# A change to a kernel

A Trainium2 kernel in Tile for eight cores. Each change is traced through the code before it is run; then its result is given, and at the end why.

## The inputs

From the reference program:

~~~python
D_MODEL = 1024
BATCH = 1
SEQ = 512
DEPTH = 2
GRID_W = 64
CTX_LEN = 256
EPS = 1e-6
RET_HEADS = 4
RET_DK = 64
RET_DV = 128
RET_CHUNK = 128
RET_DECAY_EXP = (5.0, 7.0, 9.0, 11.0)
RET_ROPE_BASE = 10000.0
POOL_GROUPS = 4
POOL_GW = 128
POOL_WINDOWS = (2, 4, 8, 16)
ATT_HEADS = 8
ATT_KV_HEADS = 2
ATT_HD = 64
ATT_WINDOW = 128
ATT_BLOCK = 128
ROPE_BASE = 10000.0
MLP_HIDDEN = 4 * D_MODEL
N_BRANCH = 3
RET_QK_W = RET_HEADS * RET_DK
RET_V_W = RET_HEADS * RET_DV
ATT_Q_W = ATT_HEADS * ATT_HD
ATT_KV_W = ATT_KV_HEADS * ATT_HD
POOL_W = POOL_GROUPS * POOL_GW
CTX_SIDE_SIZES = (RET_QK_W, RET_V_W, ATT_KV_W, ATT_KV_W)
QUERY_SIDE_SIZES = (RET_QK_W, RET_V_W, ATT_Q_W, POOL_W, N_BRANCH * D_MODEL)
IN_SIZES = CTX_SIDE_SIZES + QUERY_SIDE_SIZES
CTX_SIDE_COLS = sum(CTX_SIDE_SIZES)
IN_COLS = sum(IN_SIZES)
kernel_name = 'hybrid_retention_pool_swa_dit_block'
F32 = jnp.float32
_drawn_inputs = setup_float32
def setup_float32(seed: int = 0) -> dict:
    key = jax.random.key(0)
    ks = jax.random.split(key, 21)
    def nrm(k, shape, fan_in):
        return jax.random.normal(k, shape, F32) * fan_in ** -0.5
    def near_one(k, shape):
        return 1.0 + 0.02 * jax.random.normal(k, shape, F32)
    return {
        'x': jax.random.normal(ks[0], (BATCH, SEQ, D_MODEL), F32),
        'c': jax.random.normal(ks[1], (BATCH, D_MODEL), F32),
        'ctx': jax.random.normal(ks[2], (BATCH, CTX_LEN, D_MODEL), F32),
        'c_ctx': jax.random.normal(ks[3], (D_MODEL,), F32),
        'norm1_w': near_one(ks[4], (DEPTH, D_MODEL)),
        'norm2_w': near_one(ks[5], (DEPTH, D_MODEL)),
        'ada_w': nrm(ks[6], (DEPTH, D_MODEL, 6 * D_MODEL), D_MODEL),
        'ada_b': 0.02 * jax.random.normal(ks[7], (DEPTH, 6 * D_MODEL), F32),
        'w_in': nrm(ks[8], (DEPTH, D_MODEL, IN_COLS), D_MODEL),
        'ret_decay': jnp.asarray(RET_DECAY_EXP, F32)[None, None, :]
                     + 0.1 * jax.random.normal(ks[9], (DEPTH, 2, RET_HEADS), F32),
        'pool_w': nrm(ks[10], (DEPTH, POOL_GROUPS, POOL_GW, POOL_GW), POOL_GW),
        'pool_scale': near_one(ks[11], (DEPTH, POOL_W)),
        'q_norm_w': near_one(ks[12], (DEPTH, ATT_HD)),
        'k_norm_w': near_one(ks[13], (DEPTH, ATT_HD)),
        'attn_sink': 0.5 * jax.random.normal(ks[14], (DEPTH, ATT_HEADS), F32),
        'w_ret_out': nrm(ks[15], (DEPTH, RET_V_W, D_MODEL), RET_V_W),
        'w_pool_out': nrm(ks[16], (DEPTH, POOL_W, D_MODEL), POOL_W),
        'w_attn_out': nrm(ks[17], (DEPTH, ATT_Q_W, D_MODEL), ATT_Q_W),
        'w_out': nrm(ks[18], (DEPTH, D_MODEL, D_MODEL), D_MODEL),
        'w_mlp1': nrm(ks[19], (DEPTH, D_MODEL, MLP_HIDDEN), D_MODEL),
        'w_mlp2': nrm(ks[20], (DEPTH, MLP_HIDDEN, D_MODEL), MLP_HIDDEN),
    }
def setup_float32(seed=0):
    import zlib
    import numpy as np
    out = dict(_drawn_inputs(seed))
    spreads = {}
    factors = {'norm1_w': 3.853,
     'pool_scale': 7.291,
     'q_norm_w': 8.0,
     'k_norm_w': 8.0,
     'attn_sink': 8.0,
     'norm2_w': 8.0}
    for name, (base, spread) in spreads.items():
        noise = np.random.default_rng([zlib.crc32(name.encode()), seed]).standard_normal(out[name].shape)
        drawn = base * np.exp(spread * noise) if base else spread * noise
        out[name] = __import__('jax').numpy.asarray(drawn.astype(out[name].dtype))
    for name, factor in factors.items():
        out[name] = (out[name] * factor).astype(out[name].dtype)
    return out
def setup_inputs():
    return {k: jnp.asarray(v).astype(jnp.bfloat16) for k, v in setup_float32(0).items()}
~~~

## The kernel

This version passes the check below. Parts that the changes do not touch are left out, as marked.

~~~python
import math
import ml_dtypes
import numpy as np
from concourse import mybir
import concourse.bass as bass
BF = mybir.dt.bfloat16
F32 = mybir.dt.float32
I32 = mybir.dt.int32
AF = mybir.ActivationFunctionType
ALU = mybir.AluOpType
AX = mybir.AxisListType
G8 = [list(range(8))]
# ... lines 13 to 35 left out
def pool_tables():
    out = np.zeros((4, 128, 5, 128), np.float32)
    L = 512
    for gi, w in enumerate((2, 4, 8, 16)):
        full = np.zeros((L, L))
        for t in range(L):
            lo, hi = max(t - w // 2, 0), min(t + w // 2, L)
            full[lo:hi, t] = 1.0 / (hi - lo)
        full -= np.eye(L)
        out[gi, :, 0] = full[0:128, 0:128]
        out[gi, :, 1] = full[128:256, 128:256]
        out[gi, :, 2] = full[384:512, 384:512]
# ... lines 48 to 53 stand in the diff
        self.clock = 0.0
# ... lines 55 to 62 stand in the diff
        self.sig[name] = self.now() + lat
    def matmul(self, out, lhsT, rhs, start, stop):
        n = 1
        for d in rhs.shape[1:]:
            n *= d
        half = out.shape[0] <= 64 or lhsT.shape[0] <= 64
        self.cost += max(n, 48) / 1950.0 * (0.5 if half else 1.0)
        return self.pe.matmul(out, lhsT, rhs, start=start, stop=stop)
# ... lines 71 to 80 stand in the diff
            c = [(r, t) for r, t in c if r is not None]
# ... lines 82 to 88 stand in the diff
            self.cost = 0.0
# ... lines 90 to 105 stand in the diff
    pid = nc.partition_id()
    head = pid // 2
    kvh = pid // 4
    W = 32
    with tc.sbuf_pool(name="wp", bufs=1) as WP, tc.sbuf_pool(name="cp", bufs=1) as CP, \
            tc.sbuf_pool(name="ap", bufs=1) as AP_, tc.psum_pool(name="pp", bufs=4) as PP:
        def pbig(dt=F32, shape=None):
            return PP.tile(shape or [128, 512], dt, name="pb", tag="pb", bufs=4)
        def pwide():
            return PP.tile([128, 1024], F32, name="pw", tag="pw", bufs=2)
        SHARE = {"U": "UH", "H": "UH", "ms0": "z0", "t1": "z0", "ms1": "z1", "t2": "z1", "md0": "z2",
                 "acc": "z2", "md1": "pr", "fa": "UH", "mt": "tm1", "tg": "ys", "rt": "yt", "xb": "u", "x96": "BR1c",
                 "rs1": "qk", "sq3": "z0c", "sv": "z1c", "sr": "z1a", "st": "z1b", "h3": "pra", "u3": "prb"}
        def act(shape, dt, name, s="", bufs=1):
            return AP_.tile(shape, dt, name=name + s, tag=SHARE.get(name, name) + s, bufs=bufs)
        def const(shape, dt, name, tag=None):
            return CP.tile(shape, dt, name=name, tag=tag or name)
        V, S, GP = nc.vector, nc.scalar, nc.gpsimd
        PE = SC = Sched(nc.tensor)
        inflight = []
        def bulk(dst, src):
            d = nc.sync.dma_start(out=dst, in_=src)
# ... lines 128 to 130 left out
            inflight.append(d)
# ... lines 132 to 142 left out
        def load_ada(l):
            t = WP.tile([128, 8, 768], BF, name="ada", tag="ada")
# ... lines 145 to 164 left out
        def load_pool(l):
            pw = WP.tile([128, 4, 128], BF, name="pwt", tag="pwt")
            wpo = WP.tile([128, 4, 128], BF, name="wpo", tag="wpo")
            bulk(pw[:], ins["pool_w"][l].rearrange("g c d -> c g d"))
            bulk(wpo[:], ins["w_pool_out"][l].rearrange("(g d) n -> d g n", d=128))
            return pw, wpo
# ... lines 171 to 183 left out
            w1 = WP.tile([128, 8, 512], BF, name="w1", tag="w1")
# ... lines 185 to 191 left out
        WT = [load_tok(0)]
        rdec = const([128, 4], BF, "rdec")
        nc.scalar.dma_start(out=rdec[:], in_=ins["ret_decay"].rearrange("l d h -> (l d h)").partition_broadcast(128))
        snk = const([128, 2], BF, "snk")
        nc.scalar.dma_start(out=snk[:], in_=ins["attn_sink"].rearrange("l h -> (l h)").partition_broadcast(128))
# ... lines 197 to 203 left out
        WG = [load_gate(0)]
# ... lines 205 to 211 left out
        def late_loads():
            WM.append(load_mlp(0))
            ADA.append(load_ada(1))
            WPL.append(load_pool(1))
            WT.append(load_tok(1))
            WG.append(load_gate(1))
# ... lines 218 to 224 stand in the diff
        V.memset(identf[:], 1.0)
        GP.affine_select(identf[:], identf[:], pattern=[[-1, 128]], compare_op=ALU.is_equal, fill=0.0, base=0, channel_multiplier=1)
        V.tensor_copy(ident[:], identf[:])
        ones = const([128, 128], BF, "ones")
        V.memset(ones[:], 1.0)
        bd = const([128, 128], BF, "bd")
# ... lines 231 to 237 left out
        GP.affine_select(maskp[:], maskp[:], pattern=[[1, 128]], compare_op=ALU.is_ge, fill=-1e30, base=0, channel_multiplier=-1)
        GP.affine_select(maskn[:], maskn[:], pattern=[[-1, 128]], compare_op=ALU.is_ge, fill=-1e30, base=0, channel_multiplier=1)
# ... lines 240 to 242 left out
        GP.iota(dl, pattern=[[1, 896]], base=-384, channel_multiplier=-1, allow_small_or_imprecise_dtypes=True)
        GP.memset(dz, math.log(0.125))
        GP.affine_select(dz, dz, pattern=[[1, 896]], compare_op=ALU.not_equal, fill=math.log(0.25), base=-384, channel_multiplier=-1)
        pt = pbig(BF, [128, 8, 96])
        for k in range(8):
            PE.transpose(pt[:, k, :], x96[:, k * 128:(k + 1) * 128], ident[0:96, 0:96])
# ... lines 249 to 252 left out
        PE.transpose(ptr[:], rows[:], ident[0:68, 0:68])
# ... lines 254 to 256 left out
        psc = vec[:, 48:56].rearrange("p (l g) -> p l g", l=2)
        adab = vec[:, 56:68].rearrange("p (l j) -> p l j", l=2)
        th = const([128, 2, 8], F32, "th")
        craw = vec[:, 32:48].rearrange("p (c k) -> p c k", c=2)
        S.activation(th[:], craw, AF.Tanh, scale=0.5)
        V.scalar_tensor_tensor(th[:], th[:], 1.0, craw, op0=ALU.add, op1=ALU.mult)
# ... lines 263 to 274 stand in the diff
                cc.wait_inc(cc.sems[0], inc, acquire=[dst[:]])
        def a2a(dst, src, stream):
            with tc.collective(replica_groups=G8, shared_outs=[dst[:]], sems=1, stream=stream) as cc:
                inc = cc.remote_dma_broadcast_einops(dst[:], src, remote_sem=cc.sems[0], rearrange="R p S f -> S p R f")
                cc.wait_inc(cc.sems[0], inc, acquire=[dst[:]])
        MOD = {}
        def mods(l):
            ps = pbig(F32, [128, 6, 2])
            for j in range(6):
                for k in range(8):
                    PE.matmul(ps[:, j, :], ADA[l][:, k, j * 128:(j + 1) * 128], csil[:, k, :], start=(k == 0), stop=(k == 7))
            mine = const([128, 6, 2], F32, f"modm{l}")
            V.tensor_tensor(mine[:], ps[:], adab[:, l, :].unsqueeze(2).to_broadcast([128, 6, 2]), op=ALU.add)
# ... lines 288 to 290 left out
            A = const([128, 2, 2, 8], F32, f"A{l}")
            B = const([128, 2, 2, 8], F32, f"B{l}")
            Gt = const([128, 2, 2, 8], F32, f"G{l}")
            for c in range(2):
                V.scalar_tensor_tensor(A[:, c], mv[:, c, 1:6:3, :], 1.0, nw[:, :, l, :], op0=ALU.add, op1=ALU.mult)
# ... lines 296 to 301 left out
        def newton(v, w, tmp):
            wi = w.bitcast(I32)
            V.tensor_scalar(wi, v.bitcast(I32), 1, None, op0=ALU.logical_shift_right)
            V.tensor_scalar(wi, wi, -1.0, float(0x5F3759DF), op0=ALU.mult, op1=ALU.add)
            for _ in range(2):
                V.tensor_tensor(tmp, w, w, op=ALU.mult)
                V.scalar_tensor_tensor(tmp, tmp, -0.5, v, op0=ALU.mult, op1=ALU.mult)
                V.scalar_tensor_tensor(w, tmp, 1.5, w, op0=ALU.add, op1=ALU.mult)
# ... lines 310 to 321 stand in the diff
            h = act([128, 8, W], F32, "lnh", s)
            u = act([128, 8, W], BF, "u", s)
            V.tensor_tensor(h[:], X, r[:].unsqueeze(1).to_broadcast([128, 8, W]), op=ALU.mult)
            if (l, s) not in MOD:
                yield "mods%d" % l
            A, B, _ = MOD[l, s]
            V.tensor_tensor(h[:], h[:], A[:, w, :].unsqueeze(2).to_broadcast([128, 8, W]), op=ALU.mult)
            V.tensor_tensor(u[:], h[:], B[:, w, :].unsqueeze(2).to_broadcast([128, 8, W]), op=ALU.add)
            U = act([128, 8, 8 * W], BF, "U" if w == 0 else "H", s)
            if w == 0:
                gather(U, u[:], "u" + s, "R p k t -> S p k R t", U[:].rearrange("p k (r t) -> p k r t", r=8))
                UU[l, s, w] = U[:]
            else:
                gather(U, u[:].rearrange("p k t -> p (k t)"), "h" + s)
                UU[l, s, w] = U[:].rearrange("p r (k t) -> p r k t", k=8)
            SC.signal(f"U{l}{s}{w}", 6.5)
        def start():
            sq = act([128, 3, 8, W], BF, "sq3")
            S.activation(sq[:].rearrange("p s k t -> p (s k t)"), XTall[:].rearrange("p s k t -> p (s k t)"), AF.Square)
            ps = pbig(F32, [128, 3, W])
            for k in range(8):
                PE.matmul(ps[:], ones[:], sq[:, :, k, :], start=(k == 0), stop=(k == 7))
            v, r, tm = (act([128, 3, W], F32, nm) for nm in ("sv", "sr", "st"))
            V.tensor_scalar(v[:], ps[:], 1.0 / 1024, EPS, op0=ALU.mult, op1=ALU.add)
            newton(v[:], r[:], tm[:])
            h = act([128, 3, 8, W], F32, "h3")
            V.tensor_tensor(h[:], XTall[:], r[:].unsqueeze(2).to_broadcast([128, 3, 8, W]), op=ALU.mult)
            rope_table(0)
            mods(0)
            u = act([128, 3, 8, W], BF, "u3")
            for i, s in enumerate("cab"):
                A, B, _ = MOD[0, s]
                V.tensor_tensor(h[:, i], h[:, i], A[:, 0, :].unsqueeze(2).to_broadcast([128, 8, W]), op=ALU.mult)
                V.tensor_tensor(u[:, i], h[:, i], B[:, 0, :].unsqueeze(2).to_broadcast([128, 8, W]), op=ALU.add)
                U = act([128, 8, 8 * W], BF, "U", s)
# ... lines 357 to 366 stand in the diff
            D = const([128, 896], BF, f"D{l}")
            Dc = const([128, 640], BF, f"Dc{l}")
            tf, tb = scr1[:, 0], scr1[:, 1]
            bb = const([128, 3], F32, f"bb{l}")
            V.tensor_scalar(tf, dl, 0.0, lf, op0=ALU.max, op1=ALU.mult)
            V.tensor_scalar(bb[:, 2:3], lb, -1.0, None, op0=ALU.mult)
# ... lines 373 to 384 stand in the diff
            wcat = const([128, 2, 2, 64], BF, f"wcat{l}")
            V.memset(wcat[:], 1.0)
            V.tensor_copy(wcat[:, :, 1, :], qkw[:, l])
            cw = const([128, 4, 2, 2, 64], BF, f"cw{l}")
            sw = const([128, 4, 2, 2, 64], BF, f"sw{l}")
            for a in range(2):
                for hf in range(2):
                    V.tensor_copy(cw[:, :, a, 0, 32 * hf:32 * hf + 32], ropet[:, :, 0:32])
                    V.tensor_scalar(sw[:, :, a, 0, 32 * hf:32 * hf + 32], ropet[:, :, 32:64], -1.0 if hf == 0 else 1.0, None, op0=ALU.mult)
                    for blk in range(2):
                        o = 32 * blk + 16 * hf
                        o2 = 32 * blk + 16 * (1 - hf)
                        cs = ropet[:, :, 64 + 16 * blk:80 + 16 * blk]
                        sn = ropet[:, :, 96 + 16 * blk:112 + 16 * blk]
                        V.tensor_tensor(cw[:, :, a, 1, o:o + 16], cs, wcat[:, a, 1, o:o + 16].unsqueeze(1).to_broadcast([128, 4, 16]), op=ALU.mult)
                        V.scalar_tensor_tensor(sw[:, :, a, 1, o:o + 16], sn, -1.0 if hf == 0 else 1.0,
                                               wcat[:, a, 1, o2:o2 + 16].unsqueeze(1).to_broadcast([128, 4, 16]), op0=ALU.mult, op1=ALU.mult)
            TB[l] = dict(wcat=wcat[:].rearrange("p a h d -> p (a h d)"),
# ... lines 403 to 421 stand in the diff
            SC.signal(f"wpf{l}", 1.5)
        C0 = {"c": 0, "a": 0, "b": 2}
        QK, VT, BRB, SG, TGT, BRG, YT, HID, MD = {}, {}, {}, {}, {}, {}, {}, {}, {}
        def proj_tok(s, l, full, rope):
            yield f"U{l}{s}0"
            U, wt, T = UU[l, s, 0], WT[l], TB[l]
            c0, c1 = (0, 512) if full else (128, 448)
            a0 = 0 if full else 1
            z = act([128, 2, 256], BF, "z", s)
            vt = act([128, 2, 256], BF, "vt", s)
# ... lines 432 to 446 stand in the diff
            zz = z[:].rearrange("p c (a h d) -> p c a h d", a=2, h=2)
            qk = act([128, 2, 256], BF, "qk", s)
            for ch in range(2):
                for a in range(a0, 2):
                    V.tensor_scalar(zz[:, ch, a, 1, :], zz[:, ch, a, 1, :], r[:, ch, a:a + 1], None, op0=ALU.mult)
            if rope:
# ... lines 453 to 464 left out
                    V.tensor_tensor(oa[:, :, :, 16 * hf:16 * hf + 16], za[:, :, :, 16 - 16 * hf:32 - 16 * hf],
                                    sa[:, :, :, 16 * hf:16 * hf + 16], op=ALU.mult)
                V.tensor_tensor(t1[:], z[:], cw, op=ALU.mult)
                V.tensor_tensor(qk[:], t1[:], t2[:], op=ALU.add)
            else:
# ... lines 470 to 494 stand in the diff
            SC.signal(f"sg{l}{s}", 0.6)
        def proj_gate(s, l):
            yield f"U{l}{s}0"
            U, wg = UU[l, s, 0], WG[l]
# ... lines 499 to 510 stand in the diff
            BRG[l, s, b] = BR
            SC.signal(f"br{l}{s}{b}", 3.2)
        def tile_br(s, l):
            if (l, s) not in BRB:
                BRB[l, s] = act([128, 3, 128], BF, "br", s)
            return BRB[l, s]
# ... lines 517 to 524 stand in the diff
                src = [(ch, 0 if ch == 0 else (2 if ch == n - 1 else 1))]
                if ch > 0:
                    src.append((ch - 1, 3))
                if ch < n - 1:
                    src.append((ch + 1, 4))
                for i, (c2, m) in enumerate(src):
# ... lines 531 to 536 stand in the diff
            q0 = 128 * C0[s]
            T = TB[l]
            if s == "c":
                js = [("c", c, T["D"][:, 384 - 128 * c:640 - 128 * c]) for c in range(2)]
            else:
                js = [("c", c, T["Dc"][:, q0 + 128 - 128 * c:q0 + 384 - 128 * c]) for c in range(2)]
                for t in ("ab" if s == "a" else "ba"):
                    for c2 in range(2):
                        c = 2 * (t == "b") + c2
                        js.append((t, c2, T["D"][:, q0 + 384 - 128 * c:q0 + 640 - 128 * c]))
            pr = act([128, len(js), 256], BF, "pr", s)
            yield (f"kv{l}{s}", f"kv{l}c")
# ... lines 549 to 574 stand in the diff
            V.tensor_tensor(ro[:], ro[:], SG[l, s][:], op=ALU.mult)
            br = tile_br(s, l)
            V.tensor_tensor(br[:, 0, :], ro[:], r[:], op=ALU.mult)
            branch_gather(s, l, 0, br)
            SC.signal(f"br{l}{s}0", 5.5)
        def att_half(s, l, hf):
            ch = C0[s] + hf
            need = {"c", s}
            vs = [("c", c) for c in range(2)]
            lo = 0
            if s != "c":
# ... lines 586 to 593 stand in the diff
            for i, (t, c2) in enumerate(vs[2:]):
                o = 256 + 128 * i
                c = lo + i
                m = maskp if c < ch else (maskn if c > ch else None)
                PE.matmul(sp[:, o:o + 128], q, QK[l, t][64:128, 1, c2 * 128:(c2 + 1) * 128], start=True, stop=(m is None))
                if m is not None:
# ... lines 600 to 624 stand in the diff
                branch_gather(s, l, 2, br)
        def merge(s, l):
            wr, wa = WB[l]
            T = TB[l]
            ys = act([128, 8, W], BF, "ys", s)
            acc = act([128, 256], F32, "acc", s)
# ... lines 631 to 637 stand in the diff
                for r in range(8):
# ... lines 639 to 644 stand in the diff
                    V.tensor_tensor(acc[:], acc[:], t0[:], op=ALU.add)
                elif i == 2:
                    V.tensor_tensor(ys[:].rearrange("p s w -> p (s w)"), acc[:], t0[:], op=ALU.add)
            yt = act([128, 8, W], BF, "yt", s)
            a2a(yt, ys[:], "y" + s)
# ... lines 650 to 687 stand in the diff
                        S.copy(o, i_)
                    else:
                        V.tensor_copy(o, i_)
# ... lines 691 to 701 stand in the diff
                dst = MD[l, s, pc]
# ... lines 703 to 708 stand in the diff
                V.tensor_tensor(XT[s][:, msl, :], XT[s][:, msl, :], tmp[:, msl, :], op=ALU.add)
            yield from then(s)
# ... lines 711 to 721 stand in the diff
            gather(fa, fo[:], "h" + s)
            o = C0[s] * 128
            for g in range(4):
                eng = nc.sync if g % 2 == 0 else nc.scalar
                eng.dma_start(out=out[0, o:o + 256, 256 * g:256 * g + 256].rearrange("(r t) f -> t r f", t=32), in_=fa[32 * g:32 * g + 32])
        start()
# ... lines 728 to 766 stand in the diff
~~~

## The check

Each version is built for the chip and then run in the instruction-level simulator with its race detector on. The run must end, and the outputs must be finite and agree with the reference within bounds. A version can fail by a data race, a semaphore race, a deadlock, NaN or inf, wrong values, a read of memory that it has not written, or a refusal by the build. The simulator fills memory that was never written with NaN and refuses most reads of bytes that still belong to an earlier tile. Tile gives a tile its slot at its first write; tiles of one tag take their slots in the order in which the code first writes them, while other ready work may be reordered; a deadlock over slots is found when the kernel is built. The race detector takes semaphore waits and drains, with what follows from them, as order. Queue order serves between TensorE's matmuls and transposes, except in the row-tile case below; on another engine it does not order a compute instruction's write after an earlier compute instruction's read, whatever the distance. It also counts as data races, when nothing orders them, two engines on one PSUM bank and 32-partition quadrant, reads included; two matmuls from different row tiles of one tiling mode into one bank and quadrant; and two Pool instructions in which different Q7 cores both read or both write the same 16 partitions, the cores being counted from each operand's start partition. A wait on an engine's compute instruction covers its earlier compute instructions. Most reads of SBUF or PSUM bytes last written under another tensor's name are refused, padding included.

## Change 1, to the kernel above

~~~diff
--- before.py
+++ after.py
@@ -48,6 +48,7 @@
         out[gi, :, 3] = full[128:256, 256:384]
         out[gi, :, 4] = full[256:384, 128:256]
     return out.astype(ml_dtypes.bfloat16)
+EVAC = object()
 class Sched:
     def __init__(self, pe):
         self.pe = pe
@@ -55,8 +56,9 @@
         self.cost = 0.0
         self.threads = []
         self.sig = {}
+        self.free = {"pb": 4, "pw": 2}
     def add(self, prio, gen):
-        self.threads.append([prio, len(self.threads), gen, 0.0, ()])
+        self.threads.append([prio, len(self.threads), gen, 0.0, (), False])
     def now(self):
         return self.clock + self.cost
     def signal(self, name, lat=0.0):
@@ -71,10 +73,15 @@
     def transpose(self, out, in_, ident):
         self.cost += 0.066
         return self.pe.transpose(out, in_, ident)
+    def take(self, what):
+        assert self.free[what] > 0
+        self.free[what] -= 1
+    def give(self, what):
+        self.free[what] += 1
     def ready(self, t):
-        if any(w not in self.sig for w in t[4]):
+        if any((self.free[w[1:]] <= 0) if w[0] == "@" else (w not in self.sig) for w in t[4]):
             return None
-        return max([t[3]] + [self.sig[w] for w in t[4]])
+        return max([t[3]] + [self.sig[w] for w in t[4] if w[0] != "@"])
     def run(self):
         while self.threads:
             c = [(self.ready(t), t) for t in self.threads]
@@ -82,7 +89,7 @@
             assert c, [(t[0], t[4]) for t in self.threads]
             now = [t for r, t in c if r <= self.clock]
             if now:
-                t = min(now, key=lambda t: (t[0], t[1]))
+                t = min(now, key=lambda t: (not t[5], t[0], t[1]))
             else:
                 r, t = min(c, key=lambda x: (x[0], x[1][0], x[1][1]))
                 self.clock = r
@@ -90,16 +97,22 @@
             try:
                 y = next(t[2])
             except StopIteration:
-                y = None
                 self.threads.remove(t)
+                self.clock += self.cost
+                self.cost = 0.0
+                continue
             self.clock += self.cost
             self.cost = 0.0
-            if y is None:
-                continue
+            t[3], t[4], t[5] = self.clock, (), False
             if isinstance(y, (int, float)):
-                t[3], t[4] = self.clock + y, ()
+                t[3] += y
+            elif y is EVAC:
+                t[3] += 0.05
+                t[5] = True
             else:
-                t[3], t[4] = self.clock, (y,) if isinstance(y, str) else tuple(y)
+                ws = (y,) if isinstance(y, str) else tuple(y)
+                t[3] += sum(w for w in ws if not isinstance(w, str))
+                t[4] = tuple(w for w in ws if isinstance(w, str))
 def kernel(tc, ins, outs):
     nc = tc.nc
     out = outs[0]
@@ -218,7 +231,8 @@
             WB.append(load_br(1))
             WO.append(load_wo(1))
             WM.append(load_mlp(1))
-        early = tc.manual_schedule(engines={mybir.EngineType.PE, mybir.EngineType.DVE})
+        ORDERED = {mybir.EngineType.PE, mybir.EngineType.DVE, mybir.EngineType.Activation}
+        early = tc.manual_schedule(engines=ORDERED)
         early.__enter__()
         identf = const([128, 128], F32, "identf")
         ident = const([128, 128], BF, "ident")
@@ -263,12 +277,8 @@
         csil = const([128, 8, 2], BF, "csil")
         V.tensor_scalar(csil[:].rearrange("p k c -> p c k"), th[:], 0.5, None, op0=ALU.mult)
         lg = const([128, 4], F32, "lg")
-        S.activation(lg[:], rdec[:], AF.Exp, scale=-math.log(2.0))
-        S.activation(lg[:], lg[:], AF.Ln, scale=-1.0, bias=1.0)
         snkf = const([128, 2], F32, "snkf")
         nsnk = const([128, 2], F32, "nsnk")
-        V.tensor_copy(snkf[:], snk[:])
-        V.tensor_scalar(nsnk[:], snkf[:], -1.0, None, op0=ALU.mult)
         def gather(dst, src, stream, pattern="R p f -> S p R f", out_ap=None):
             with tc.collective(replica_groups=G8, shared_outs=[dst[:]], sems=1, stream=stream) as cc:
                 inc = cc.remote_dma_broadcast_einops(dst[:] if out_ap is None else out_ap, src, remote_sem=cc.sems[0], repeat=pattern)
@@ -310,12 +320,16 @@
         UU = {}
         def norm_gather(s, l, w, tail=0.0):
             X = XT[s]
+            yield tail
             sq = act([128, 8, W], BF, "sq", s)
             S.activation(sq[:], X, AF.Square)
-            yield 0.7 + tail
+            yield (0.45, "@pb")
+            SC.take("pb")
             ps = pbig(F32, [128, W])
             for k in range(8):
                 PE.matmul(ps[:], ones[:], sq[:, k, :], start=(k == 0), stop=(k == 7))
+            yield EVAC
+            SC.give("pb")
             v, r, tm = (act([128, W], F32, nm, s) for nm in ("lnv", "lnr", "lnt"))
             V.tensor_scalar(v[:], ps[:], 1.0 / 1024, EPS, op0=ALU.mult, op1=ALU.add)
             newton(v[:], r[:], tm[:])
@@ -357,10 +371,12 @@
                 gather(U, u[:, i], "u" + s, "R p k t -> S p k R t", U[:].rearrange("p k (r t) -> p k r t", r=8))
                 UU[0, s, 0] = U[:]
                 SC.signal(f"U0{s}0", 3.0 + 1.5 * i)
-            decay_tables(0)
-            rope_table(1)
-            decay_tables(1)
-            late_loads()
+            S.activation(lg[:], rdec[:], AF.Exp, scale=-math.log(2.0))
+            S.activation(lg[:], lg[:], AF.Ln, scale=-1.0, bias=1.0)
+            V.tensor_copy(snkf[:], snk[:])
+            V.tensor_scalar(nsnk[:], snkf[:], -1.0, None, op0=ALU.mult)
+            for _ in decay_tables(0):
+                pass
         TB = {}
         def decay_tables(l):
             lf, lb = lg[:, 2 * l:2 * l + 1], lg[:, 2 * l + 1:2 * l + 2]
@@ -373,12 +389,14 @@
             V.tensor_scalar(tb, dl, 0.0, bb[:, 2:3], op0=ALU.min, op1=ALU.mult)
             V.tensor_tensor(tf, tf, tb, op=ALU.add)
             V.tensor_tensor(tf, tf, dz, op=ALU.add)
+            yield 3.5
             S.activation(D[:], tf, AF.Exp)
             V.tensor_scalar(bb[:, 0:1], lf, 256.0, math.log(0.125), op0=ALU.mult, op1=ALU.add)
             V.tensor_scalar(bb[:, 1:2], lb, 512.0, math.log(0.125), op0=ALU.mult, op1=ALU.add)
             e1, e2 = tb[:, 0:640], tf[:, 0:640]
             S.activation(e1, dl[:, 256:896], AF.Exp, scale=lf, bias=bb[:, 0:1])
             S.activation(e2, dl[:, 256:896], AF.Exp, scale=bb[:, 2:3], bias=bb[:, 1:2])
+            yield 3.0
             V.tensor_tensor(Dc[:], e1, e2, op=ALU.add)
             TB[l].update(D=D, Dc=Dc)
         def rope_table(l):
@@ -403,19 +421,26 @@
                          cw=cw[:].rearrange("p c a h d -> p c (a h d)"), sw=sw[:].rearrange("p c a h d -> p c (a h d)"))
         def pool_fold(l):
             pw, wpo = WPL[l]
+            yield "@pb"
+            SC.take("pb")
             ptp = pbig(BF, [128, 4, 128])
             for g in range(4):
                 PE.transpose(ptp[:, g, :], pw[:, g, :], ident[:])
+            yield EVAC
+            SC.give("pb")
             pwT = const([128, 4, 128], BF, "pwT", "pwT")
             V.tensor_copy(pwT[:], ptp[:])
             wps = const([128, 4, 128], BF, "wps", "wps")
             V.tensor_tensor(wps[:], wpo[:], psc[:, l, :].unsqueeze(2).to_broadcast([128, 4, 128]), op=ALU.mult)
-            yield 1.0
+            yield (1.0, "@pw")
+            SC.take("pw")
             pf = pwide()
             for r in range(8):
                 for h in range(2):
                     PE.matmul(pf[64 * h:64 * h + 64, r * 128:(r + 1) * 128],
                               pwT[:, r // 2, 64 * (r % 2):64 * (r % 2) + 64], wps[:, r // 2, :], start=True, stop=True)
+            yield EVAC
+            SC.give("pw")
             wpf = const([128, 8, 128], BF, "wpf", "wpf")
             S.copy(wpf[:].rearrange("p r n -> p (r n)"), pf[:])
             TB[l]["wpf"] = wpf
@@ -432,15 +457,18 @@
             ssq = act([128, 2, 2], F32, "ssq", s)
             junk = act([128, 64], F32, "junk")
             for ch in range(2):
+                yield "@pb"
+                SC.take("pb")
                 ps = pbig()
                 for k in range(8):
                     PE.matmul(ps[:, c0:c1], U[:, k, ch * 128:(ch + 1) * 128], wt[:, k, c0:c1], start=(k == 0), stop=(k == 7))
+                yield EVAC
+                SC.give("pb")
                 for a in range(a0, 2):
                     S.activation(junk[:], ps[:, 64 + 128 * a:128 + 128 * a], AF.Square, accum_out=ssq[:, ch, a:a + 1])
                 V.tensor_copy(z[:, ch, c0:256], ps[:, c0:256])
                 S.copy(vt[:, ch, 0:c1 - 256], ps[:, 256:c1])
-                if ch == 0:
-                    yield 0.0
+            yield 0.7
             v, r, tm = (act([128, 2, 2], F32, nm, s) for nm in ("qv", "qr", "qt"))
             V.tensor_scalar(v[:, :, a0:2], ssq[:, :, a0:2], 1.0 / 64, EPS, op0=ALU.mult, op1=ALU.add)
             newton(v[:, :, a0:2], r[:, :, a0:2], tm[:, :, a0:2])
@@ -470,25 +498,32 @@
                 q0 = 0 if full else 128
                 V.tensor_tensor(qk[:, :, q0:256], z[:, :, q0:256],
                                 T["wcat"][:, q0:256].unsqueeze(1).to_broadcast([128, 2, 256 - q0]), op=ALU.mult)
-            SC.signal(f"vt{l}{s}", 1.0)
-            yield 5.0 if rope else 4.0
+            VT[l, s] = vt
+            SC.signal(f"vt{l}{s}", 0.0)
+            yield (3.2 if rope else 2.2, "@pb")
+            SC.take("pb")
             qkT = act([128, 2, 256], BF, "qkT", s)
             pt = pbig(BF, [128, 2, 256])
             for a in range(a0, 2):
                 for ch in range(2):
                     PE.transpose(pt[:, a, ch * 128:(ch + 1) * 128], qk[:, ch, a * 128:(a + 1) * 128], ident[:])
+            yield EVAC
+            SC.give("pb")
             S.copy(qkT[:, a0:2, :], pt[:, a0:2, :])
-            QK[l, s], VT[l, s] = qkT, vt
-            SC.signal(f"kv{l}{s}", 0.9)
+            QK[l, s] = qkT
+            SC.signal(f"kv{l}{s}", 0.6)
         def proj_rg(s, l):
-            yield f"U{l}{s}0"
+            yield (f"U{l}{s}0", "@pb")
             U, wg = UU[l, s, 0], WG[l]
+            SC.take("pb")
             ps = pbig()
             for k in range(8):
                 for hf in range(2):
                     PE.matmul(ps[64 * hf:64 * hf + 64, 0:128], wg[:, k, 0:64], U[:, k, hf * 128:hf * 128 + 128], start=(k == 0), stop=(k == 7))
             tg = act([128, 128], F32, "tg", s)
             sg = act([128, 128], F32, "sg", s)
+            yield EVAC
+            SC.give("pb")
             S.activation(tg[:], ps[:, 0:128], AF.Tanh, scale=0.5)
             V.scalar_tensor_tensor(sg[:], tg[:], 1.0, ps[:, 0:128], op0=ALU.add, op1=ALU.mult)
             SG[l, s] = sg
@@ -499,12 +534,15 @@
             TG = act([128, 3, 256], BF, "TG", s)
             TGT[l, s] = TG
             for b in (1, 2, 0):
+                yield "@pb"
+                SC.take("pb")
                 ps = pbig()
                 for k in range(8):
                     PE.matmul(ps[:, 0:256], wg[:, k, 64 + 128 * b:192 + 128 * b], U[:, k, :], start=(k == 0), stop=(k == 7))
+                yield EVAC
+                SC.give("pb")
                 S.activation(TG[:, b, :], ps[:, 0:256], AF.Tanh, scale=0.5)
-                SC.signal(f"tg{l}{s}{b}", 0.5)
-                yield 0.0
+                SC.signal(f"tg{l}{s}{b}", 0.4)
         def branch_gather(s, l, b, br):
             BR = act([128, 8, 128], BF, f"BR{b}", s)
             gather(BR, br[:, b, :], f"b{b}" + s)
@@ -517,8 +555,9 @@
         def pool_branch(s, l):
             n = 2 if s == "c" else 4
             vs = ("c",) if s == "c" else ("a", "b")
-            yield [f"kv{l}{t}" for t in vs]
+            yield ["@pb"] + [f"vt{l}{t}" for t in vs]
             br = tile_br(s, l)
+            SC.take("pb")
             ps = pbig()
             for hf in range(2):
                 ch = C0[s] + hf
@@ -531,6 +570,8 @@
                     vt = VT[l, "c"] if s == "c" else VT[l, "ab"[c2 // 2]]
                     PE.matmul(ps[64 * hf:64 * hf + 64, 0:128], vt[:, c2 % 2, 192:256], bmat[:, m, :],
                               start=(i == 0), stop=(i == len(src) - 1))
+            yield EVAC
+            SC.give("pb")
             S.copy(br[:, 1, :], ps[:, 0:128])
             branch_gather(s, l, 1, br)
         def ret_branch(s, l):
@@ -549,26 +590,36 @@
             for i, (t, c, d) in enumerate(js):
                 if f"kv{l}{t}" not in SC.sig or SC.sig[f"kv{l}{t}"] > SC.clock:
                     yield f"kv{l}{t}"
+                yield "@pb"
+                SC.take("pb")
                 ps = pbig()
                 PE.matmul(ps[:, 0:256], QK[l, t][0:64, 1, c * 128:(c + 1) * 128], QK[l, s][0:64, 0, :], start=True, stop=True)
+                yield EVAC
+                SC.give("pb")
                 V.tensor_tensor(pr[:, i, :], ps[:, 0:256], d, op=ALU.mult)
-                yield 0.0 if i < len(js) - 1 else 0.7
+            yield (0.5, "@pb")
+            SC.take("pb")
             po = pbig()
             for o in range(2):
                 for i, (t, c, d) in enumerate(js):
                     for hf in range(2):
                         PE.matmul(po[64 * hf:64 * hf + 64, o * 128:(o + 1) * 128], VT[l, t][:, c, 64 * o:64 * o + 64],
                                   pr[:, i, hf * 128:(hf + 1) * 128], start=(i == 0), stop=(i == len(js) - 1))
+            yield EVAC
+            SC.give("pb")
             s1 = act([128, 256], BF, "rs1", s)
             ro = act([128, 128], F32, "ro", s)
             S.activation(s1[:], po[:, 0:256], AF.Square)
             V.tensor_copy(ro[:], po[:, 0:128])
             if f"sg{l}{s}" not in SC.sig:
                 yield f"sg{l}{s}"
-            yield 0.6
+            yield (0.5, "@pb")
+            SC.take("pb")
             pq = pbig()
             PE.matmul(pq[:, 0:128], bd[:], s1[:, 0:128], start=True, stop=False)
             PE.matmul(pq[:, 0:128], bd[:], s1[:, 128:256], start=False, stop=True)
+            yield EVAC
+            SC.give("pb")
             v, r, tm = (act([128, 128], F32, nm, s) for nm in ("rv", "rr", "rt"))
             V.tensor_scalar(v[:], pq[:, 0:128], 4.0 / 128, 4.0 * EPS, op0=ALU.mult, op1=ALU.add)
             newton(v[:], r[:], tm[:])
@@ -586,8 +637,9 @@
                 lo, hi = max(ch - 1, 0), min(ch + 1, 3)
                 vs += [("ab"[c // 2], c % 2) for c in range(lo, hi + 1)]
                 need |= {t for t, _ in vs}
-            yield [f"kv{l}{t}" for t in sorted(need)]
+            yield ["@pw"] + [f"kv{l}{t}" for t in sorted(need)]
             br = tile_br(s, l)
+            SC.take("pw")
             sp = pwide()
             q = QK[l, s][64:128, 0, hf * 128:(hf + 1) * 128]
             PE.matmul(sp[:, 0:256], q, QK[l, "c"][64:128, 1, 0:256], start=True, stop=True)
@@ -600,25 +652,35 @@
                     PE.matmul(sp[:, o:o + 128], ident[:], m[:], start=False, stop=True)
             ncol = 128 * len(vs)
             st_ = act([128, 6], F32, "ast", bufs=3)
+            yield EVAC
             V.tensor_reduce(st_[:, 0:1], sp[:, 0:ncol], axis=AX.X, op=ALU.max)
             V.tensor_scalar(st_[:, 1:2], st_[:, 0:1], -0.125, nsnk[:, l:l + 1], op0=ALU.mult, op1=ALU.min)
+            yield 0.9
+            SC.give("pw")
             P = act([128, 640], BF, "ap", bufs=3)
             S.activation(P[:, 0:ncol], sp[:, 0:ncol], AF.Exp, scale=0.125, bias=st_[:, 1:2], accum_out=st_[:, 2:3])
             S.activation(st_[:, 3:4], snkf[:, l:l + 1], AF.Exp, bias=st_[:, 1:2])
+            yield 0.9
             V.tensor_tensor(st_[:, 4:5], st_[:, 2:3], st_[:, 3:4], op=ALU.add)
             V.reciprocal(st_[:, 5:6], st_[:, 4:5])
             dg = act([128, 128], BF, "adg", bufs=3)
             V.tensor_scalar(dg[:], ident[:], st_[:, 5:6], None, op0=ALU.mult)
-            yield 2.9
+            yield (0.5, "@pw")
+            SC.take("pw")
             pt = pwide()
             for b in range(len(vs)):
                 PE.matmul(pt[:, b * 128:(b + 1) * 128], P[:, b * 128:(b + 1) * 128], dg[:], start=True, stop=True)
+            yield EVAC
+            SC.give("pw")
             PT = act([128, 640], BF, "apt", bufs=3)
             S.copy(PT[:, 0:ncol], pt[:, 0:ncol])
-            yield 0.9
+            yield (0.75, "@pb")
+            SC.take("pb")
             po = pbig()
             for b, (t, c2) in enumerate(vs):
                 PE.matmul(po[64 * hf:64 * hf + 64, 0:128], VT[l, t][:, c2, 128:192], PT[:, b * 128:(b + 1) * 128], start=(b == 0), stop=(b == len(vs) - 1))
+            yield EVAC
+            SC.give("pb")
             S.copy(br[64 * hf:64 * hf + 64, 2, :], po[64 * hf:64 * hf + 64, 0:128])
             SC.signal(f"at{l}{s}{hf}")
             if f"at{l}{s}{1 - hf}" in SC.sig:
@@ -631,7 +693,8 @@
             t0 = act([128, 256], F32, "mt", s)
             hv = lambda ap: ap.rearrange("p (h t) -> p h t", h=2)
             for i, b in enumerate((1, 2, 0)):
-                yield (f"br{l}{s}{b}", f"tg{l}{s}{b}", f"wpf{l}")
+                yield (f"br{l}{s}{b}", f"tg{l}{s}{b}", f"wpf{l}", "@pw")
+                SC.take("pw")
                 wb = (wr, T["wpf"], wa)[b]
                 ps = pwide()
                 BR, TG = BRG[l, s, b], TGT[l, s]
@@ -639,6 +702,8 @@
                     for hf in range(2):
                         PE.matmul(ps[:, hf * 512:hf * 512 + 128], wb[64 * hf:64 * hf + 64, r, :],
                                   BR[64 * hf:64 * hf + 64, r, :], start=(r == 0), stop=(r == 7))
+                yield EVAC
+                SC.give("pw")
                 pv = ps[:].rearrange("p (h n) -> p h n", h=2)[:, :, 0:128]
                 V.scalar_tensor_tensor(hv((acc if i == 0 else t0)[:]), hv(TG[:, b, :]), 1.0, pv, op0=ALU.add, op1=ALU.mult)
                 if i == 1:
@@ -650,38 +715,49 @@
             YT[l, s] = yt
             SC.signal(f"yt{l}{s}", 3.5)
         def out_proj(s, l):
-            yield f"yt{l}{s}"
+            yield (f"yt{l}{s}", "@pb")
+            SC.take("pb")
             wo, yt = WO[l], YT[l, s]
             ps = pbig(F32, [128, 8, W])
             for m in range(8):
                 for k in range(8):
                     PE.matmul(ps[:, m, :], wo[:, k, m * 128:(m + 1) * 128], yt[:, k, :], start=(k == 0), stop=(k == 7))
+            yield EVAC
+            SC.give("pb")
             Gt = MOD[l, s][2]
             tmp = act([128, 8, W], F32, "lnh", s)
             V.tensor_tensor(tmp[:], ps[:], Gt[:, 0, :].unsqueeze(2).to_broadcast([128, 8, W]), op=ALU.mult)
             V.tensor_tensor(XT[s], XT[s], tmp[:], op=ALU.add)
-            yield from norm_gather(s, l, 1, 1.0)
+            yield from norm_gather(s, l, 1, 0.8)
         def mlp(s, l):
             yield f"U{l}{s}1"
             H = UU[l, s, 1]
             w1, w2 = WM[l]
             hid = act([128, 4, 256], BF, "hid", bufs=2)
             for mc in range(4):
+                yield "@pb"
+                SC.take("pb")
                 ps = pbig()
                 for k in range(8):
                     PE.matmul(ps[:, 0:256], w1[:, k, mc * 128:(mc + 1) * 128], H[:, :, k, :], start=(k == 0), stop=(k == 7))
+                yield EVAC
+                SC.give("pb")
                 rl = act([128, 256], BF, "rl", bufs=3)
                 S.activation(rl[:], ps[:, 0:256], AF.Relu)
                 V.tensor_tensor(hid[:, mc, :], rl[:], ps[:, 0:256], op=ALU.mult)
-                yield 0.0 if mc < 3 else 1.0
+            yield 0.6
             for pc in range(2):
                 src = act([128, 8, 4, W], BF, f"ms{pc}", s)
                 for mi in range(0, 4, 2):
+                    yield "@pb"
+                    SC.take("pb")
                     ps = pbig()
                     for j in range(2):
                         m = pc * 4 + mi + j
                         for kk in range(4):
                             PE.matmul(ps[:, j * 256:(j + 1) * 256], w2[:, kk, m * 128:(m + 1) * 128], hid[:, kk, :], start=(kk == 0), stop=(kk == 3))
+                    yield EVAC
+                    SC.give("pb")
                     o = src[:, :, mi:mi + 2, :].rearrange("p s m w -> p m s w")
                     i_ = ps[:].rearrange("p (m s w) -> p m s w", m=2, s=8)
                     if mi == 0:
@@ -691,11 +767,11 @@
                         dst = act([128, 8, 4 * W], BF, f"md{pc}", s)
                         a2a(dst, src[:].rearrange("p s m w -> p s (m w)"), f"m{pc}" + s)
                         MD[l, s, pc] = dst
-                        SC.signal(f"md{l}{s}{pc}", 4.0)
-                    yield 0.0
+                        SC.signal(f"md{l}{s}{pc}", 3.5)
         def mlp_sum(s, l, then):
             for pc in range(2):
-                yield f"md{l}{s}{pc}"
+                yield (f"md{l}{s}{pc}", "@pb")
+                SC.take("pb")
                 if pc == 0:
                     Gt = MOD[l, s][2]
                     tmp = act([128, 8, W], F32, "lnh", s)
@@ -703,6 +779,8 @@
                 ps = pbig()
                 for r in range(8):
                     PE.matmul(ps[:, 0:128], ident[:], dst[:, r, :], start=(r == 0), stop=(r == 7))
+                yield EVAC
+                SC.give("pb")
                 msl = slice(pc * 4, pc * 4 + 4)
                 V.tensor_tensor(tmp[:, msl, :], ps[:, 0:128].rearrange("p (m w) -> p m w", m=4),
                                 Gt[:, 1, msl].unsqueeze(2).to_broadcast([128, 4, W]), op=ALU.mult)
@@ -711,11 +789,14 @@
         def finish_out(s):
             xb = act([128, 8, W], BF, "xb", s)
             V.tensor_copy(xb[:], XT[s])
-            yield 1.0
+            yield (0.4, "@pb")
+            SC.take("pb")
             pt = pbig(F32, [128, 2, 128])
             for j in range(2):
                 for g in range(4):
                     PE.matmul(pt[32 * g:32 * g + 32, j, :], xb[:, 2 * g + j, :], ident[:], start=True, stop=True)
+            yield EVAC
+            SC.give("pb")
             fo = act([128, 256], BF, "fo", s)
             V.tensor_copy(fo[:], pt[:].rearrange("p m f -> p (m f)"))
             fa = act([128, 8, 256], BF, "fa", s)
@@ -728,39 +809,50 @@
         early.__exit__(None, None, None)
         SC.clock = SC.cost = 0.0
         def mods_thread(l):
-            yield f"ada{l}"
+            yield (f"ada{l}", "@pb")
             mods(l)
             SC.signal(f"mods{l}", 4.0)
         def fold_thread(l):
             yield f"pl{l}"
             yield from pool_fold(l)
-        SC.sig["pl0"] = 5.0
+        SC.sig["pl0"] = 12.0
         SC.sig["ada1"] = 35.0
         SC.add(40, fold_thread(0))
         SC.add(35, mods_thread(1))
+        def tables1():
+            rope_table(1)
+            yield 4.0
+            yield from decay_tables(1)
+            late_loads()
+            SC.signal("late")
+        SC.add(0, tables1())
         def fold1():
             yield ("yt0c", "yt0a", "yt0b")
             yield from pool_fold(1)
         SC.add(60, fold1())
         def next_norm(s):
             yield from norm_gather(s, 1, 0, 0.7)
+        def gated(l, gen):
+            if l == 1:
+                yield "late"
+            yield from gen
         PR = {"a": 1, "b": 2, "c": 20}
         for l in range(2):
             last = l == 1
             base = 0 if last else 100
             for s in "cab":
-                SC.add(base + {"c": 30, "a": 31, "b": 32}[s] if l == 0 else 25, proj_tok(s, l, not last or s != "c", s != "c"))
+                SC.add(base + {"c": 30, "a": 31, "b": 32}[s] if l == 0 else 25, gated(l, proj_tok(s, l, not last or s != "c", s != "c")))
             for s in ("ab" if last else "cab"):
                 p = (50 if last else 0) + PR[s]
-                SC.add(p + 27, ret_branch(s, l))
-                SC.add(p + 25, att_half(s, l, 0))
-                SC.add(p + 25, att_half(s, l, 1))
-                SC.add(p + 26, pool_branch(s, l))
-                SC.add(p + 28, proj_rg(s, l))
-                SC.add(p + 140, proj_gate(s, l))
-                SC.add(p + 15, merge(s, l))
-                SC.add(p + 10, out_proj(s, l))
-                SC.add(p + 5, mlp(s, l))
-                SC.add(p + 2, mlp_sum(s, l, finish_out if last else next_norm))
-        with tc.manual_schedule(engines={mybir.EngineType.PE}):
+                SC.add(p + 27, gated(l, ret_branch(s, l)))
+                SC.add(p + 25, gated(l, att_half(s, l, 0)))
+                SC.add(p + 25, gated(l, att_half(s, l, 1)))
+                SC.add(p + 26, gated(l, pool_branch(s, l)))
+                SC.add(p + 28, gated(l, proj_rg(s, l)))
+                SC.add(p + 140, gated(l, proj_gate(s, l)))
+                SC.add(p + 15, gated(l, merge(s, l)))
+                SC.add(p + 10, gated(l, out_proj(s, l)))
+                SC.add(p + 5, gated(l, mlp(s, l)))
+                SC.add(p + 2, gated(l, mlp_sum(s, l, finish_out if last else next_norm)))
+        with tc.manual_schedule(engines=ORDERED):
             SC.run()
~~~

### Trace

1. The diff, in order.
- `EVAC` and `Sched`: adds the counters `free = {"pb": 4, "pw": 2}`, the calls `take`/`give`, "@" waits, and a flag `t[5]` that lets evacuations go first.
- `ORDERED`: PE, DVE and now Activation. It applies to the early part and to `SC.run()`, which had only PE before.
- `lg`, `snkf`, `nsnk`: their writers move to the end of `start()`. `decay_tables` becomes a generator, and the layer 1 tables and `late_loads` move into thread `tables1`, with a `"late"` gate on layer 1.
- `norm_gather`, `pool_fold`, `proj_tok`, `proj_rg`, `proj_gate`, `pool_branch`, `ret_branch`, `merge`, `out_proj`, `mlp`, `mlp_sum`, `finish_out`: a yield between the matmuls and the reads of their PSUM tile.
- `att_half`: the softmax is cut by two `yield 0.9`. It touches tags `ast`, `ap`, `adg`, `apt` (bufs=3) and `pw` (2).
- `VT` is published with `vt`; `pool_branch` waits on `vt`. Latencies change and `pl0` becomes 12.0.

2. PSUM counters. Is a slot ever given back before its last read is emitted? In `proj_tok` the order is `SC.give("pb")`, then Square, `tensor_copy` and `S.copy`, with no yield before the last of them. In `att_half`, `give("pw")` stands directly before the `AF.Exp` read. `mods_thread` waits on "@pb" without a take, but allocates, writes and reads in one step. Four one-bank and two two-bank tiles make eight banks. PSUM slots are therefore never over-requested in emission order. Closed.

3. Moved table reads. `lg` is written in `start()` before `decay_tables(0)`, which is drained there by `for _ in ...: pass`. `tables1` runs `rope_table(1)`, waits 4.0, and reads `lg` later. `scr1` is shared by both layers' tables, with layer 0 fully emitted first. Layer 1 users pass `yield "late"`, which follows `late_loads()`, so `WT[1]` and `TB[1]` exist. `nsnk` is written before `att_half`. Closed.

4. `pool_branch` now waits on `vt`. `VT[l, s] = vt` stands before that signal, and its matmul reads only `VT` and `bmat`. Closed.

5. What does ordering three engines require of SBUF slots? With Activation and DVE in emission order, a tile's first write must not be emitted while the tile whose slot it takes still has accesses to be emitted later on that same engine. Otherwise the write waits for a release that stands behind it in its own queue. SBUF tags have no counter like `free`, so tags shared between streams need a check: `junk` (1), `hid` (2), `rl` (3), and `ast`, `ap`, `adg`, `apt` (3). `rl` is written and read within one step and closes.

6. `junk`, one slot: one tile per `proj_tok`, written for ch=0 and again for ch=1 across yields. In layer 0 the start-up costs sum to about 2.2, so `U0c0`, `U0a0`, `U0b0` come at about 5.2, 6.7, 8.2. `proj_rg` c runs to 5.7, then c ch0 (8 x 512/1950 = 2.1) to 7.8. In the 0.05 gap `proj_rg` a (priority 29) beats `proj_tok` a (131). Then come c's evacuation, `proj_rg` b, c ch1 to 11.0, and a ch0 to 13.1. At 13.1 c's second evacuation goes before a's first. At 13.1 the fold (40) fills a's gap ahead of b. So layer 0 stays ordered by luck of times.

7. In layer 1 all `proj_tok` have priority 25. If two have their U, the second's ch0 fills the first's 0.05 gap; then the first's ch0 evacuation and its ch1 matmuls are issued, and the second's flagged evacuation comes before the first's ch1 evacuation. The second's `junk` then waits for the first tile, whose last write is behind it on Activation. Whether U1a and U1b are that close depends on estimated times, so this is possible rather than certain.

8. `ast`, three slots. The tile `st_` is now written by DVE at the reduce, used on Activation 0.9 later, and finished on DVE (`st_[:, 4:5]`, the reciprocal, `dg`) another 0.9 later. How many halves can be open? In layer 0, c's two halves need only `kv0c` and a hf0 needs c and a, both earlier; at `kv0b` the halves a1, b0 and b1 become ready, which is three. That fits.

9. Layer 1 has a0, a1, b0, b1, all needing `kv1c`. Stream c has `PR` 20 against 1 and 2; its gate is 160 against 141 and 142, its mlp 25 against 6 and 7. Two `mlp` streams of about 8.4 each alternate in each other's gaps and leave c little room, so `U1c` comes last by the numbers, and `kv1c` releases all four halves together.

10. Trace from that moment, t=0, both `pw` slots free:
- a0 costs 0.066+0.033+0.033+0.066 = 0.20.
- a1 costs 0.30 and ends at 0.50. a0's reduce is emitted at 0.50, its next step due 1.40. a1's reduce is at about 0.56, next step 1.46.
- `free["pw"]` is 0, so retention steps of 0.066 fill the PE.
- About 1.42: a0 does `give("pw")` and the Exps; its DVE remainder is due about 2.32. b0 takes the slot, matmuls end about 1.72.
- 1.72: a1 gives its slot, remainder due about 2.62. b1 takes it, matmuls end about 1.92. b0's reduce is emitted there: third `st_`.
- About 1.98: b1's reduce is emitted, the fourth `st_`, before a0's remainder at 2.32.

11. Consequence. `V.tensor_reduce(st_[:, 0:1], ...)` of b1 is the first write of the fourth tile. None of the three earlier tiles can be released: each still needs `V.tensor_tensor(st_[:, 4:5], ...)`, behind it on the ordered DVE. That is a cycle. Does an unordered engine break it? `ORDERED` contains DVE, so no. In the earlier text the reduce to `dg` formed one step, and DVE was not held in order in the run.

12. `hid`, two slots, three streams. When a and b are both between their first and second halves (`yield 0.6`), c's mc=0 may be issued. Its DVE write then needs a's `hid` to be freed, while DVE copies of a's later products stand behind it. PSUM slots may or may not let this drain, so it is one more possible cycle in layer 0.

13. Remaining places. No new operand changes engine or memory. Bank conflicts and collective semaphores are untouched in kind: Tile still makes the waits for dependencies. No value formula changes, so neither a race nor wrong values are suggested.

14. Weighing. PSUM rotation is well guarded, but the SBUF tags shared across threads are not, while emission order is newly binding on DVE and Activation. The softmax statistic tile with three slots and four simultaneous layer 1 halves closes a cycle; `junk` and `hid` give further chances. Such a slot cycle is found when the kernel is built. The forecast is a deadlock; the remaining doubt lies in the simulated times that decide how many threads overlap.

Verdict before the run: it deadlocks (chance of passing: 14 in 100).

### Result

The version deadlocked.

~~~text
concourse.bass_interp.DeadlockException: Deadlock detected!
Tile w1_585 (needed by I-587, InstDMACopy from kernel.py::140) is waiting for a slot of tag 'w1' (without tag= or offset=, a tile's tag is its name) of pool 'wp' (bufs=1); all of that tag's slots are held by w1_537.
Tile Ub_2292 (needed by I-2293, InstRemoteDMABroadcastHostgenTriggerAnt from kernel.py::283) is waiting for a slot of tag 'UHb' of pool 'ap' (bufs=1); all of that tag's slots are held by Hb_1858.
Tile hid_1923 (needed by I-1947, InstTensorTensor from kernel.py::747) is waiting for a slot of tag 'hid' (without tag= or offset=, a tile's tag is its name) of pool 'ap' (bufs=2); all of that tag's slots are held by hid_1864, hid_1898.
Tile pb_1983 (needed by I-1984, InstMatmult from kernel.py::72) is waiting for a slot of tag 'pb' (without tag= or offset=, a tile's tag is its name) of pool 'pp' (bufs=4); all of that tag's slots are held by pb_1924, pb_1936, pb_1961, pb_1971.
If the tiles on a line above must be live at the same time, raise bufs= for their tag or give some of them another tag.
Core 0, ins I-590, InstDMACopy from kernel.py::140 deadlocked waiting for instruction I-587, InstDMACopy from kernel.py::140 to complete in instruction I-590
Core 0, ins I-591, InstDMACopy from kernel.py::140 deadlocked waiting for instruction I-588, InstDMACopy from kernel.py::140 to complete in instruction I-591
Core 0, ins I-1960, InstTensorTensor from kernel.py::747 deadlocked waiting for instruction I-1947, InstTensorTensor from kernel.py::747 to start in instruction I-1960
Core 0, ins I-1982, InstTensorTensor from kernel.py::747 deadlocked waiting for instruction I-1960, InstTensorTensor from kernel.py::747 to start in instruction I-1982
Core 0, ins I-1985, InstMatmult from kernel.py::72 deadlocked waiting for instruction I-1984, InstMatmult from kernel.py::72 to start in instruction I-1985
[cut]
~~~

## Trying a fix

Step 12 found this: `hid_1864` and `hid_1898` fill tag `hid`; I-1947, first write of `hid_1923`, blocks DVE's I-1960 and I-1982, pinning the four `pb` tiles. Emission must count SBUF slots. Steps 7 and 10 name the siblings `junk` and attention's three-slot tags, mended too.

~~~diff
--- before.py
+++ after.py
@@ -57,5 +57,5 @@
         self.threads = []
         self.sig = {}
-        self.free = {"pb": 4, "pw": 2}
+        self.free = {"pb": 4, "pw": 2, "hid": 2, "at": 3}
     def add(self, prio, gen):
         self.threads.append([prio, len(self.threads), gen, 0.0, (), False])
@@ -456,5 +456,4 @@
             vt = act([128, 2, 256], BF, "vt", s)
             ssq = act([128, 2, 2], F32, "ssq", s)
-            junk = act([128, 64], F32, "junk")
             for ch in range(2):
                 yield "@pb"
@@ -465,4 +464,5 @@
                 yield EVAC
                 SC.give("pb")
+                junk = act([128, 64], F32, "junk")
                 for a in range(a0, 2):
                     S.activation(junk[:], ps[:, 64 + 128 * a:128 + 128 * a], AF.Square, accum_out=ssq[:, ch, a:a + 1])
@@ -638,5 +638,6 @@
                 vs += [("ab"[c // 2], c % 2) for c in range(lo, hi + 1)]
                 need |= {t for t, _ in vs}
-            yield ["@pw"] + [f"kv{l}{t}" for t in sorted(need)]
+            yield ["@pw", "@at"] + [f"kv{l}{t}" for t in sorted(need)]
+            SC.take("at")
             br = tile_br(s, l)
             SC.take("pw")
@@ -682,4 +683,5 @@
             yield EVAC
             SC.give("pb")
+            SC.give("at")
             S.copy(br[64 * hf:64 * hf + 64, 2, :], po[64 * hf:64 * hf + 64, 0:128])
             SC.signal(f"at{l}{s}{hf}")
@@ -731,5 +733,6 @@
             yield from norm_gather(s, l, 1, 0.8)
         def mlp(s, l):
-            yield f"U{l}{s}1"
+            yield (f"U{l}{s}1", "@hid")
+            SC.take("hid")
             H = UU[l, s, 1]
             w1, w2 = WM[l]
@@ -769,4 +772,5 @@
                         MD[l, s, pc] = dst
                         SC.signal(f"md{l}{s}{pc}", 3.5)
+            SC.give("hid")
         def mlp_sum(s, l, then):
             for pc in range(2):
~~~

A third `mlp` now starts only after another stream's last `hid` matmul is emitted; a fourth attention half waits until a `PT` is consumed; each `junk` lives within one step. Holders still need only PSUM slots, which always come back, so the counters cannot lock each other. No SBUF is added. The doubt is a hidden second fault: the emission order shifts, and tags shared between layers, or left-out lines on Activation, may still clash. Chance of passing: 76 in 100.

The patched version passed the check.

The pass confirms that the reported cycle is gone; the patch cures the fault for the check and was not run on a chip. It gives up a third `mlp` in flight. The `junk` and "at" hunks mend cycles that no run showed, and none was tested alone. "Steps 7 and 10 name" covers too much: step 10 counts only `st_`; `ap`, `adg` and `apt` stand in step 5. One tile per stream for `hid`, space permitting, is another place.

## Why change 1 failed

On an engine held in emission order, a tile's first write that waits for its slot holds back all that is emitted behind it there. If every slot of the tag is held by a tile of which a last access is among what is held back, or depends on it through another engine or a PSUM slot, a cycle closes. The rule comes from `ORDERED` in `tc.manual_schedule` together with the slot rule. Before the change, `SC.run()` held only PE in order, so a multiply that waited for a slot of `hid` did not hold back later multiplies on DVE into `hid` tiles that already had their slot. The yields between `mc` steps and before the `w2` matmuls were there already.

On a chip. The build stops while the instructions are being ordered, so no program exists and nothing reaches a chip.

The trace in hindsight. Steps 10, 11 and 14 put first another cycle, the fourth `st_` of layer 1, which the message does not mention and no run shows; the patched version bounds it by "at": 3. `junk` (steps 6 and 7) was not reported either; the patched version makes its tile within one step. Step 12's "DVE copies of a's later products stand behind it" omits PE: the message shows a matmul held with all four `pb` slots taken. The DVE instructions in the printed part of the message are all multiplies of one line, 747, the line that writes `hid`; no copy of a product is among them, and the message is cut. Step 2's "never over-requested in emission order" counts emission only; the slots stayed held here. The times in steps 6, 9 and 10 rest partly on estimated signals and left-out lines. Step 5's rule, "on that same engine", is too narrow: accesses still to come on another ordered engine can close a cycle too. Step 3's "Layer 1 users pass `yield "late"`" is too wide: `mods_thread(1)` and `fold1` use `ADA[1]`, `WPL[1]` and `TB[1]` without that gate and rest on other signals, though nothing in the message turns on it.

To carry over. When a change puts more engines into emission order and adds yields inside threads, count for every shared SBUF tag how many tiles can be open at once, begun but with accesses still to be emitted, against bufs, as is done for PSUM. Where the count exceeds bufs, see whether one of those accesses can come to wait for the held write.
